# A change to a kernel

A Trainium2 kernel in Tile for eight cores. Each change is traced through the code before it is run; then its result is given, and at the end why.

## The inputs

From the reference program:

~~~python
D_MODEL = 1024
BATCH = 1
SEQ = 512
DEPTH = 2
HEAD_DIM = 64
FOX_HEADS = 8
NSA_HEADS = 8
NSA_KV_GROUPS = 2
NSA_GROUP_SIZE = NSA_HEADS // NSA_KV_GROUPS
CMP_BLOCK = 32
CMP_STRIDE = 16
SLC_BLOCK = 64
N_SELECT = 16
WINDOW = 512
Q_BLOCK = 128
POOL_WINDOWS = (2, 4, 8, 16)
POOL_GROUP = D_MODEL // len(POOL_WINDOWS)
FFN_HIDDEN = -(-8 * D_MODEL // (3 * 256)) * 256
RMS_EPS = 1e-6
NEG_INF = -1e30
BIG = 1e30
N_EVEN = (DEPTH + 1) // 2
N_ODD = DEPTH // 2
MIX_WIDTH = (FOX_HEADS + NSA_HEADS) * HEAD_DIM
KV_DIM = NSA_KV_GROUPS * HEAD_DIM
IN_SIZES = (FOX_HEADS * HEAD_DIM, FOX_HEADS * HEAD_DIM, FOX_HEADS * HEAD_DIM, FOX_HEADS,
            NSA_HEADS * HEAD_DIM, KV_DIM, KV_DIM, KV_DIM, KV_DIM, KV_DIM, KV_DIM, 3 * NSA_HEADS)
IN_COLS = sum(IN_SIZES)
kernel_name = "fox_nsa_pool_hybrid_trunk"
_drawn_inputs = setup_float32
def setup_float32(seed: int = 0) -> dict:
    key = jax.random.key(0)
    ks = jax.random.split(key, 13)
    f32 = jnp.float32
    dh = HEAD_DIM
    x = jax.random.normal(ks[0], (BATCH, SEQ, D_MODEL), f32)
    norm_g = 1.0 + 0.05 * jax.random.normal(ks[1], (DEPTH, 4, D_MODEL), f32)
    attn_w_in = jax.random.normal(ks[2], (N_EVEN, D_MODEL, IN_COLS), f32) * D_MODEL ** -0.5
    fox_b_f = jax.random.uniform(ks[3], (N_EVEN, FOX_HEADS), f32, 1.0, 4.0)
    nsa_cmp_pe = 0.1 * jax.random.normal(ks[4], (N_EVEN, 2, CMP_BLOCK, dh), f32)
    nsa_cmp_w1 = jax.random.normal(ks[5], (N_EVEN, 2, CMP_BLOCK * dh, dh), f32) * (CMP_BLOCK * dh) ** -0.5
    nsa_cmp_w2 = jax.random.normal(ks[6], (N_EVEN, 2, dh, dh), f32) * dh ** -0.5
    attn_w_out = jax.random.normal(ks[7], (N_EVEN, MIX_WIDTH, D_MODEL), f32) * MIX_WIDTH ** -0.5
    pool_w = jax.random.normal(ks[8], (N_ODD, len(POOL_WINDOWS), POOL_GROUP, POOL_GROUP), f32) * POOL_GROUP ** -0.5
    pool_scale = 1.0 + 0.1 * jax.random.normal(ks[9], (N_ODD, D_MODEL), f32)
    ffn_w_gate = jax.random.normal(ks[10], (DEPTH, D_MODEL, FFN_HIDDEN), f32) * D_MODEL ** -0.5
    ffn_w_up = jax.random.normal(ks[11], (DEPTH, D_MODEL, FFN_HIDDEN), f32) * D_MODEL ** -0.5
    ffn_w_down = jax.random.normal(ks[12], (DEPTH, FFN_HIDDEN, D_MODEL), f32) * FFN_HIDDEN ** -0.5
    return {"x": x, "norm_g": norm_g, "attn_w_in": attn_w_in, "fox_b_f": fox_b_f,
            "nsa_cmp_pe": nsa_cmp_pe, "nsa_cmp_w1": nsa_cmp_w1, "nsa_cmp_w2": nsa_cmp_w2,
            "attn_w_out": attn_w_out, "pool_w": pool_w, "pool_scale": pool_scale,
            "ffn_w_gate": ffn_w_gate, "ffn_w_up": ffn_w_up, "ffn_w_down": ffn_w_down}
def setup_float32(seed=0):
    import zlib
    import numpy as np
    out = dict(_drawn_inputs(seed))
    spreads = {}
    factors = {}
    for name, (base, spread) in spreads.items():
        noise = np.random.default_rng([zlib.crc32(name.encode()), seed]).standard_normal(out[name].shape)
        drawn = base * np.exp(spread * noise) if base else spread * noise
        out[name] = __import__('jax').numpy.asarray(drawn.astype(out[name].dtype))
    for name, factor in factors.items():
        out[name] = (out[name] * factor).astype(out[name].dtype)
    return out
def setup_inputs():
    return {k: jnp.asarray(v).astype(jnp.bfloat16) for k, v in setup_float32(0).items()}
~~~

## The kernel

This version passes the check below.

~~~python
import contextlib
import numpy as np
import ml_dtypes
from concourse import bass, mybir
from concourse.libnrt import (PhysicalAddress, get_dma_mask_from_physical, logical_to_physical_core_id)
BF = mybir.dt.bfloat16
F32 = mybir.dt.float32
A = mybir.AluOpType
ACT = mybir.ActivationFunctionType
AX = mybir.AxisListType
D = 1024
EPS = 1e-6
NEG = -1e30
def input_shard_spec():
    return {
        "ffn_w_gate": (None, None, "hbm"),
        "ffn_w_up": (None, None, "hbm"),
        "ffn_w_down": (None, "hbm", None),
    }
def _consts():
    bf = ml_dtypes.bfloat16
    p = np.arange(128)
    ident = (p[:, None] == p[None, :]).astype(np.float32)
    mask_s = np.where(p[None, :] <= p[:, None], 0.0, NEG).astype(np.float32)
    tri = (p[:, None] <= p[None, :]).astype(np.float32)
    ones = np.ones((128, 384), np.float32)
    t = np.arange(512)
    n = np.arange(32)
    cm_s = np.where((t[:, None] >= 16 * n[None, :] + 31) & (n[None, :] < 31), 0.0, NEG).astype(np.float32)
    cm_s = cm_s.reshape(4, 128, 32).transpose(1, 0, 2).reshape(128, 128)
    c1 = np.concatenate([ident, mask_s], axis=1).astype(bf)
    c2 = np.concatenate([tri, ones, cm_s], axis=1).astype(bf)
    qx = np.zeros((64, 512), np.float32)
    qx[0] = 1.0
    qx[32] = 1.0
    kx = np.zeros((8, 64, 512 + 512 + 512 + 128), np.float32)
    for r in range(8):
        s = 2.0 ** (-(r + 1.0))
        kx[r, :, 0:512] = qx
        b = (s * t).astype(np.float32)
        hi = b.astype(bf).astype(np.float32)
        for o in (512, 1024):
            kx[r, 0, o:o + 512] = hi
            kx[r, 32, o:o + 512] = b - hi
        b = (s * (16 * n[:31] + 31)).astype(np.float32)
        hi = b.astype(bf).astype(np.float32)
        kx[r, 0, 1536:1567] = hi
        kx[r, 32, 1536:1567] = b - hi
    band = np.zeros((8, 128, 4, 128), np.float32)
    halo = np.zeros((8, 16, 4, 128), np.float32)
    for r in range(8):
        g = r // 2
        for wi, w in enumerate((2, 4, 8, 16)):
            for i in range(128):
                cnt = min(g * 128 + i + 1, w)
                for d in range(w):
                    j = i - d
                    if j >= 0:
                        band[r, j, wi, i] += 1.0 / cnt
                    elif g > 0:
                        halo[r, 16 + j, wi, i] += 1.0 / cnt
                band[r, i, wi, i] -= 1.0
    return (c1, c2, qx.astype(bf), kx.astype(bf), band.astype(bf).reshape(8, 128, 512),
            halo.astype(bf).reshape(8, 16, 512))
class _InOrder:
    def __init__(self, tc, eng):
        self._tc, self._eng, self._last = tc, eng, None
    def __getattr__(self, name):
        fn = getattr(self._eng, name)
        def call(*a, **k):
            with (self._tc.issue_after(self._last.ins) if self._last is not None else contextlib.nullcontext()):
                self._last = fn(*a, **k)
            return self._last
        return call
def _route(arm, rank_from, rank_to, limit):
    base = arm.logical - arm.logical % 8
    src = logical_to_physical_core_id(base + rank_from, arm.node_id_4, trn_type="TRN2")
    dst = logical_to_physical_core_id(base + rank_to, arm.node_id_4, trn_type="TRN2")
    full = get_dma_mask_from_physical(src, dst)
    mask, cnt = 0, 0
    for e in range(16):
        if full >> e & 1 and cnt < limit:
            mask |= 1 << e
            cnt += 1
    assert cnt == limit, (cnt, limit, hex(full))
    pa = PhysicalAddress.from_phys(dst)
    return pa.pnc, pa.rid, mask
def kernel(tc, ins, outs):
    nc = tc.nc
    V, S, G, T = nc.vector, nc.scalar, nc.gpsimd, nc.tensor
    x, win = ins["x"][0], ins["attn_w_in"][0]
    ng = ins["norm_g"]
    out = outs[0][0]
    c1, c2, qx, kx, band, halo = _consts()
    d_c1 = nc.inline_tensor(c1, name="c_1")
    d_c2 = nc.inline_tensor(c2, name="c_2")
    d_qx = nc.inline_tensor(qx, name="c_qx")
    d_kx = nc.inline_tensor(kx, name="c_kx")
    d_band = nc.inline_tensor(band, name="c_band")
    d_halo = nc.inline_tensor(halo, name="c_halo")
    groups = [list(range(8))]
    with contextlib.ExitStack() as es:
        P = es.enter_context(tc.sbuf_pool(name="sb", bufs=1))
        W = es.enter_context(tc.sbuf_pool(name="wk", bufs=2))
        H = es.enter_context(tc.sbuf_pool(name="hp", bufs=2))
        p1es = contextlib.ExitStack()
        P1 = p1es.enter_context(tc.sbuf_pool(name="p1", bufs=1))
        W1 = p1es.enter_context(tc.sbuf_pool(name="w1p", bufs=2))
        PS = es.enter_context(tc.psum_pool(name="ps", bufs=8))
        def ps(dt=F32, w=512):
            return PS.tile([128, w], dt, name="ps", tag="ps")
        last, hold = [], []
        def dma(**kw):
            with (after(last[0]) if last else contextlib.nullcontext()):
                last[:] = [nc.sync.dma_start(**kw)]
            if hold:
                tc.add_manual_dep(last[0].ins, hold.pop().ins.name,
                                  mybir.DependencyInfo(mybir.DependencyClass.Sync, mybir.DependencyReason.DATA),
                                  reason="bulk loads stay behind an exchange")
        def gate(inst):
            hold[:] = [inst]
        def after(inst):
            return tc.issue_after(inst.ins)
        xs = P1.tile([128, 4, D], BF, name="xs", tag="xs")
        wi = P1.tile([128, 8, 356], BF, name="wi")
        winr = win.rearrange("(k p) c -> p k c", p=128)
        def ldw(c0, src, n):
            dma(out=wi[:, :, c0:c0 + n], in_=winr[:, :, bass.ds(src, n)])
        cb = P.tile([128, 256], BF, name="cb")
        gr = P1.tile([64, 128], BF, name="gr")
        pe = P1.tile([32, 2, 64], BF, name="pe")
        dma(out=cb[:], in_=d_c1[:, :])
        for t in range(4):
            dma(out=xs[:, t, :], in_=x[t * 128:(t + 1) * 128, :])
            if t == 0:
                dma(out=gr[:], in_=ng.rearrange("l i (k p) -> (l i k) p", p=128))
            if t == 3:
                dma(out=pe[:], in_=ins["nsa_cmp_pe"][0].rearrange("k s d -> s k d"))
        c2t = P1.tile([128, 640], BF, name="c2t")
        q_f = P1.tile([128, 512], BF, name="q_f")
        pid = nc.sync.partition_id()
        grp4 = nc.s_assert_within(pid >> 2, 0, 1)
        grp2 = nc.s_assert_within(pid >> 1, 0, 3)
        top2 = nc.s_assert_within((pid + 2) >> 3, 0, 1)
        h64 = pid * 64
        ldw(0, nc.s_assert_within(h64 + top2 * 128 + 2056, 2056, 2632), 64)
        ldw(64, h64 + 1544, 64)
        ldw(256, h64 + 1024, 64)
        ldw(320, nc.s_assert_within(pid * 32 + grp4 * 128 + 2440, 2440, 2792), 32)
        ldw(352, pid + 1536, 1)
        ldw(353, pid * 3 + 2824, 3)
        ldw(128, h64, 64)
        ldw(192, h64 + 512, 64)
        kn = P1.tile([128, 1664], BF, name="kn")
        bfx = P1.tile([128, 1], BF, name="bfx")
        dma(out=bfx[:], in_=ins["fox_b_f"][0:1, bass.ds(pid, 1)].partition_broadcast(128).rearrange("p a b -> p (a b)"))
        w1 = P1.tile([128, 32, 128], BF, name="w1")
        w2 = P1.tile([128, 192], BF, name="w2")
        G.memset(w2[:], 0.0)
        G.memset(w1[:], 0.0)
        ident = cb[:, 0:128]
        mask_s = cb[:, 128:256]
        triones = c2t[:, 0:512]
        cm_s = c2t[:, 512:640]
        q_n, k_s, k_w, k_c = kn[:, 0:512], kn[:, 512:1024], kn[:, 1024:1536], kn[:, 1536:1664]
        xo = P.tile([128, D], BF, name="xo")
        wo = P.tile([128, 8, D], BF, name="wo")
        gb = P.tile([128, 5, D], BF, name="gb")
        def ldg(k, src):
            dma(out=gb[:, k, :], in_=src.partition_broadcast(128))
        wg = [P.tile([128, 8, 1408], BF, name="wg0", tag="wga"), None]
        wu = [P.tile([128, 8, 1408], BF, name="wu0"), None]
        wd = [P.tile([128, 11, D], BF, name="wd0"), None]
        wp = P.tile([128, 8, 256], BF, name="wp")
        bd = P.tile([128, 4, 128], BF, name="bd")
        hb = P.tile([16, 4, 128], BF, name="hb")
        cgs = [(0, 512), (512, 512), (1024, 384)]
        FFNW = {"g": (wg, "ffn_w_gate"), "u": (wu, "ffn_w_up")}
        def ldgu(l, cg, which="gu", ks=(0, 4)):
            c0, n = cgs[cg]
            for wn in which:
                w, src = FFNW[wn]
                for k in ks:
                    dma(out=w[l][:, k:k + 4, c0:c0 + n],
                        in_=ins[src][l, k * 128:(k + 4) * 128, c0:c0 + n].rearrange("(k p) c -> p k c", p=128))
        def ldd(l):
            for c0 in (0, 512):
                for k in range(0, 11, 4):
                    n = min(4, 11 - k)
                    dma(out=wd[l][:, k:k + n, c0:c0 + 512],
                        in_=ins["ffn_w_down"][l, k * 128:(k + n) * 128, c0:c0 + 512].rearrange("(k p) c -> p k c", p=128))
        wz = P.tile([128, 512], BF, name="wz")
        V.memset(wz[:], 0.0)
        mhalf = P.tile([128, 4], F32, name="mhalf")
        G.memset(mhalf[:], -0.5)
        va = P1.tile([128, 4, 3, 65], BF, name="va")
        G.memset(va[:], 1.0)
        vc_aug = P1.tile([128, 65], BF, name="vc_aug")
        V.memset(vc_aug[:], 1.0)
        fin = P.tile([128, 3, D], BF, name="fin")
        gg = P1.tile([128, 3, 4], F32, name="gg")
        V.memset(fin[:], 0.0)
        hg = P1.tile([128, 128], BF, name="hg")
        G.memset(hg[:], 0.0)
        neg1 = P1.tile([128, 128], BF, name="neg1")
        G.memset(neg1[:], -1.0)
        eA = P.tile([128, 8, 512], BF, name="eA")
        eB = P.tile([128, 8, 128], BF, name="eB")
        a2r = P.tile([128, 8, 128], BF, name="a2r")
        rcv = [P.tile([128, D], BF, name=f"rcv{l}") for l in range(2)]
        hal = P.tile([16, D], BF, name="hal")
        cc = es.enter_context(tc.collective(replica_groups=groups, shared_outs=[eA[64:128, :, :], eB[:], a2r[:], rcv[0][:], rcv[1][:], hal[:], fin[:]], sems=12))
        def warm(n, dep=None):
            pw = ps()
            for _ in range(n):
                T.matmul(pw[:], lhsT=wz[:, 0:128] if dep is None else dep, rhs=wz[:], start=True, stop=True)
        S.preload_act_table_set("natural_log_exp_and_others")
        warm(6)
        ss = P1.tile([128, 4], F32, name="ss")
        rs = P1.tile([128, 4], F32, name="rs")
        gT = P.tile([128, 64], F32, name="gT")
        uT = P1.tile([128, 8, 512], BF, name="uT", tag="uT")
        pg_ = ps(BF, 1024)
        ptp = ps(BF)
        T.transpose(pg_[:, 0:64], gr[:], ident[0:64, 0:64])
        V.tensor_copy(gT[:], pg_[:, 0:64])
        idf = P.tile([128, 128], F32, name="idf")
        V.tensor_copy(idf[:], ident)
        sq = []
        for t in range(4):
            jk = P1.tile([128, D], BF, name="jk", tag="jk")
            with (after(sq[-1]) if sq else contextlib.nullcontext()):
                sq.append(S.activation(out=jk[:], in_=xs[:, t, :], func=ACT.Square, scale=1.0 / 32.0, accum_out=ss[:, t:t + 1]))
        for t in range(4):
            pt = ps(BF, 1024)
            nk = 5 if t == 3 else 8
            for k in range(nk):
                T.transpose(pt[:, k * 128:(k + 1) * 128], xs[:, t, k * 128:(k + 1) * 128], ident)
            if t == 3:
                pt2 = ps(BF, 1024)
                for k in range(nk, 8):
                    T.transpose(pt2[:, k * 128:(k + 1) * 128], xs[:, t, k * 128:(k + 1) * 128], ident)
            if t == 3:
                T.transpose(ptp[:, 0:32], pe[:].rearrange("p a b -> p (a b)"), ident[0:32, 0:32])
            warm((1, 1, 2, 0)[t])
            V.tensor_tensor(uT[:, 0:nk, t * 128:(t + 1) * 128], pt[:, 0:nk * 128].rearrange("p (a b) -> p a b", a=nk),
                            gT[:, 0:nk].unsqueeze(2).to_broadcast([128, nk, 128]), A.mult)
            with after(sq[3]):
                for k in range(nk, 8):
                    last_act = S.activation(out=uT[:, k, t * 128:(t + 1) * 128], in_=pt2[:, k * 128:(k + 1) * 128], func=ACT.Copy, scale=gT[:, k:k + 1])
        prev = None
        rp = P1.tile([128, 2, 4], BF, name="rp")
        for (c0, c1_) in ((0, 2), (2, 3), (3, 4)):
            with (after(prev) if prev else contextlib.nullcontext()):
                prev = G.tensor_scalar(ss[:, c0:c1_], ss[:, c0:c1_], EPS, None, A.add)
            with after(prev):
                prev = G.tensor_tensor(rs[:, c0:c1_], ss[:, c0:c1_], mhalf[:, c0:c1_], A.pow)
            with after(prev):
                prev = G.tensor_copy(rp[:, 0, c0:c1_], rs[:, c0:c1_])
            with after(prev):
                prev = G.tensor_tensor(rp[:, 1, c0:c1_], rs[:, c0:c1_], rp[:, 0, c0:c1_], A.subtract)
        k_f = P1.tile([128, 512], BF, name="k_f")
        c_t = P1.tile([128, 544], BF, name="c_t")
        V, S, T = _InOrder(tc, nc.vector), _InOrder(tc, nc.scalar), _InOrder(tc, nc.tensor)
        rsb = P1.tile([128, 512], F32, name="rsb")
        prs = [ps(), ps()]
        pk = [ps(), ps()]
        KP = [(0, 256), (256, 256)]
        aS = P1.tile([128, 512], BF, name="aS")
        bS = P1.tile([128, 4, 32], BF, name="bS")
        for c, (c0, n) in enumerate(KP):
            def row(t):
                for h in range(2):
                    T.matmul(prs[c][:, t * 128:(t + 1) * 128], lhsT=rp[:, h, t:t + 1].to_broadcast([128, 128]), rhs=ident, start=h == 0, stop=h == 1)
            row(2 * c)
            if c == 0:
                row(1)
            for k in range(8):
                T.matmul(pk[c][:, 0:n], lhsT=wi[:, k, 0:128], rhs=uT[:, k, c0:c0 + n], start=k == 0, stop=k == 7)
            if c == 1:
                row(3)
            with (after(last_act) if c == 0 else contextlib.nullcontext()):
                S.copy(out=rsb[:, c0:c0 + n], in_=prs[c][:, c0:c0 + n])
            i_aS = V.tensor_tensor(aS[64:128, c0:c0 + n], pk[c][0:64, 0:n], rsb[0:64, c0:c0 + n], A.mult)
        inc = cc.remote_dma_broadcast_einops(eA[64:128, :, :], aS[64:128, :], remote_sem=cc.sems[10], repeat="R p f -> S p R f")
        dma(out=kn[0:64, :], in_=d_kx[bass.ds(pid, 1), :, :].rearrange("o p c -> p (o c)"))
        gate(i_aS)
        dma(out=c2t[:], in_=d_c2[:, :])
        dma(out=q_f[64:128, :], in_=d_qx[:, :])
        for kv in range(2):
            dma(out=w1[kv * 64:(kv + 1) * 64, :, kv * 64:(kv + 1) * 64],
                in_=ins["nsa_cmp_w1"][0, kv].rearrange("(s d) o -> d s o", d=64))
        dma(out=w2[0:64, 64:128], in_=ins["nsa_cmp_w2"][0, 0])
        dma(out=w2[64:128, 128:192], in_=ins["nsa_cmp_w2"][0, 1])
        zz = P1.tile([128, 4, 4], F32, name="zz")
        pv = ps()
        pv3 = pv[:, 0:400].rearrange("p (t c) -> p t c", t=4)
        for t in range(4):
            for k in range(8):
                T.matmul(pv[:, t * 100:t * 100 + 100], lhsT=uT[:, k, t * 128:(t + 1) * 128], rhs=wi[:, k, 256:356], start=k == 0, stop=k == 7)
        for c, (c0, n) in enumerate(KP):
            V.scalar_tensor_tensor(q_n[64:128, c0:c0 + n], pk[c][64:128, 0:n], 0.125, rsb[64:128, c0:c0 + n], A.mult, A.mult)
        V.tensor_tensor(zz[:], pv3[:, :, 96:100], rs[:].unsqueeze(2).to_broadcast([128, 4, 4]), A.mult)
        V.tensor_tensor(bS[:], pv3[:, :, 64:96], rs[:].unsqueeze(2).to_broadcast([128, 4, 32]), A.mult)
        inc2 = cc.remote_dma_broadcast_einops(eB[:], bS[:].rearrange("p a b -> p (a b)"), remote_sem=cc.sems[11], repeat="R p f -> S p R f")
        z0 = P1.tile([128, 4], F32, name="z0")
        V.tensor_scalar(z0[:], zz[:, :, 0], bfx[:, 0:1], None, A.add)
        az = P1.tile([128, 4], F32, name="az")
        V.scalar_tensor_tensor(az[:], z0[:], -1.0, z0[:], A.mult, A.max)
        S.activation(out=az[:], in_=az[:], func=ACT.Exp, scale=-1.0)
        S.activation(out=az[:], in_=az[:], func=ACT.Ln, bias=1.0)
        V.tensor_scalar(gg[:].rearrange("p b t -> p t b"), zz[:, :, 1:4], -1.0, 80.0, A.mult, A.min)
        S.activation(out=gg[:], in_=gg[:], func=ACT.Exp)
        for t in range(4):
            S.activation(out=va[:, t, 0, 0:64], in_=pv3[:, t, 0:64], func=ACT.Copy, scale=rs[:, t:t + 1])
        pq = ps()
        def g2(k):
            T.matmul(pq[:], lhsT=wi[:, k, 128:256], rhs=uT[:, k, :], start=k == 0, stop=k == 7)
        for k in range(5):
            g2(k)
        lf = P1.tile([128, 4], F32, name="lf")
        lh = P1.tile([128, 2, 4], BF, name="lh")
        V.tensor_copy(out=c_t[:, 512:544], in_=ptp[:, 0:32])
        gv = nc.s_assert_within(nc.vector.partition_id() >> 2, 0, 1)
        gp = nc.s_assert_within(nc.gpsimd.partition_id() >> 2, 0, 1)
        cc.wait_inc(cc.sems[10], inc, acquire=[eA[64:128, :, :]])
        def slot(k):
            return eA[64:128, bass.ds(gv + k, 1), :].rearrange("p o f -> p (o f)")
        V.tensor_copy(k_s[64:128, :], slot(4))
        V.scalar_tensor_tensor(lf[:], z0[:], 0.0, az[:], A.min, A.subtract)
        V.tensor_scalar(lh[:, 0, :], lf[:], -1.0, None, A.mult)
        V.scalar_tensor_tensor(lh[:, 1, :], lf[:], -1.0, lh[:, 0, :], A.mult, A.subtract)
        V.tensor_scalar(gg[:], gg[:], 1.0, None, A.add)
        G = _InOrder(tc, nc.gpsimd)
        i_kw = G.tensor_copy(k_w[64:128, :], eA[64:128, bass.ds(gp + 6, 1), :].rearrange("p o f -> p (o f)"))
        gate(i_kw)
        for hf in range(2):
            dma(out=wo[hf * 64:(hf + 1) * 64, :, :],
                in_=ins["attn_w_out"][0, hf * 512:(hf + 1) * 512, :].rearrange("(r d) c -> d r c", d=64))
        dma(out=xo[:], in_=x[bass.ds(grp2 * 128, 128), :])
        ldg(0, ng[0, 1])
        ldgu(0, 0)
        cc.wait_inc(cc.sems[11], inc2, acquire=[eB[:]])
        for hf in range(2):
            G.tensor_copy(c_t[hf * 64:(hf + 1) * 64, 0:512], eA[64:128, bass.ds(gp + 2 * hf, 1), :].rearrange("p o f -> p (o f)"))
        for vi in range(2):
            G.tensor_copy(va[:, :, 1 + vi, 0:64].rearrange("p t (s c) -> p s t c", s=2),
                          eB[:, bass.ds(gp * 2 + 4 * vi, 2), :].rearrange("p s (t c) -> p s t c", t=4))
        nm = P1.tile([128, 4, 4], F32, name="nm")
        OFF = (0, 128, 384, 768)
        pb = P1.tile([128, 4096], BF, name="pb", tag="xs")
        pTa = P1.tile([128, 4096], BF, name="pTa", tag="uT")
        def s_one(a, q, k, qt):
            n = (qt + 1) * 128
            pp = ps()
            T.matmul(pp[:, 0:n], lhsT=q[:, qt * 128:n], rhs=k[:, 0:n], start=True, stop=False)
            T.matmul(pp[:, qt * 128:n], lhsT=ident, rhs=mask_s, start=False, stop=True)
            V.tensor_reduce(out=nm[:, a, qt:qt + 1], in_=pp[:, 0:n], axis=AX.X, op=A.max, negate=True)
            S.activation(out=pb[:, a * 1280 + OFF[qt]:a * 1280 + OFF[qt] + n], in_=pp[:, 0:n], func=ACT.Exp, bias=nm[:, a, qt:qt + 1])
        def t_pass(a, gi, on_vector=False):
            c0, n = ((0, 768), (768, 512))[gi]
            pt = ps(BF, 1024)
            for c in range(0, n, 128):
                T.transpose(pt[:, c:c + 128], pb[:, a * 1280 + c0 + c:a * 1280 + c0 + c + 128], ident)
            (V.tensor_copy if on_vector else S.copy)(out=pTa[:, a * 1280 + c0:a * 1280 + c0 + n], in_=pt[:, 0:n])
        a2s = P.tile([128, 8, 128], BF, name="a2s", tag="snd")
        ot = P1.tile([128, 4, 128], BF, name="ot")
        oacc = P1.tile([128, 4, 64], F32, name="oacc")
        pTc = P1.tile([32, 512], BF, name="pTc")
        def branch(a, vcol, gate, last):
            po = ps()
            pv3 = po[:, 0:260].rearrange("p (t c) -> p t c", t=4)
            for qt in range(4):
                if a == 3:
                    T.matmul(po[:, qt * 65:qt * 65 + 65], lhsT=pTc[:, qt * 128:(qt + 1) * 128], rhs=vc_aug[0:32, :], start=True, stop=True)
                    continue
                for kt in range(qt + 1):
                    T.matmul(po[:, qt * 65:qt * 65 + 65], lhsT=pTa[:, a * 1280 + OFF[qt] + kt * 128:a * 1280 + OFF[qt] + kt * 128 + 128], rhs=va[:, kt, vcol, :],
                             start=kt == 0, stop=kt == qt)
            rq = P1.tile([128, 4], F32, name=f"rq{a}")
            if gate is None:
                V.tensor_scalar(rq[:], po[:, 64:260:65], 1e-30, None, A.max)
            else:
                V.scalar_tensor_tensor(rq[:], po[:, 64:260:65], 1e-30, gg[:, gate, :], A.max, A.mult)
            V.reciprocal(rq[:], rq[:])
            rb = rq[:].unsqueeze(2).to_broadcast([128, 4, 64])
            if a == 0:
                V.tensor_tensor(ot[:, :, 0:64], pv3[:, :, 0:64], rb, A.mult)
            elif a == 1:
                V.tensor_tensor(oacc[:], pv3[:, :, 0:64], rb, A.mult)
            else:
                for qt in range(4):
                    V.scalar_tensor_tensor(ot[:, qt, 64:128] if last else oacc[:, qt, :], pv3[:, qt, 0:64], rq[:, qt:qt + 1], oacc[:, qt, :], A.mult, A.add)
        for qt in range(4):
            s_one(1, q_n, k_s, qt)
        for k in range(5, 8):
            g2(k)
        pc = ps()
        for h in range(2):
            for t in range(4):
                T.matmul(pc[:, t * 128:512], lhsT=lh[:, h, t:t + 1].to_broadcast([128, 128]), rhs=triones[:, 0:512 - t * 128],
                         start=h == 0 and t == 0, stop=h == 1 and t == 3)
        S.copy(out=k_f[64:128, :], in_=pc[64:128, :])
        V.scalar_tensor_tensor(q_f[0:64, :], pq[0:64, :], 0.125, rsb[0:64, :], A.mult, A.mult)
        V.tensor_tensor(k_f[0:64, :], pq[64:128, :], rsb[64:128, :], A.mult)
        s_one(2, q_n, k_w, 0)
        s_one(2, q_n, k_w, 1)
        T.matmul(pc[:], lhsT=neg1[64:65, :], rhs=k_f[64:65, :], start=False, stop=True, skip_group_check=True)
        S.copy(out=k_f[96:128, :], in_=pc[96:128, :])
        s_one(2, q_n, k_w, 2)
        s_one(2, q_n, k_w, 3)
        t_pass(1, 0)
        pkv = ps()
        for s in range(32):
            T.matmul(pkv[:, 0:33], lhsT=w1[:, s, :], rhs=c_t[:, s:s + 513:16], start=s == 0, stop=s == 31)
        hb1 = P1.tile([128, 1], F32, name="hb1")
        hcv = P1.tile([128, 31], F32, name="hcv")
        c2_ = P1.tile([128, 31], F32, name="c2_")
        V.tensor_copy(hb1[:], pkv[:, 32:33])
        V.tensor_scalar(hcv[:], pkv[:, 0:31], hb1[:, 0:1], None, A.add)
        s_one(0, q_f, k_f, 3)
        V.scalar_tensor_tensor(c2_[:], hcv[:], 0.044715, hcv[:], A.mult, A.mult)
        t_pass(1, 1)
        s_one(0, q_f, k_f, 2)
        V.scalar_tensor_tensor(c2_[:], c2_[:], 1.0, hcv[:], A.add, A.mult)
        s_one(0, q_f, k_f, 1)
        V.tensor_scalar(c2_[:], c2_[:], -1.5957691216057308, 80.0, A.mult, A.min)
        S.activation(out=c2_[:], in_=c2_[:], func=ACT.Exp)
        s_one(0, q_f, k_f, 0)
        V.tensor_scalar(c2_[:], c2_[:], 1.0, None, A.add)
        V.reciprocal(c2_[:], c2_[:])
        V.tensor_tensor(hg[:, 0:31], c2_[:], hcv[:], A.mult)
        t_pass(2, 1, True)
        t_pass(2, 0, True)
        pkc = ps()
        T.matmul(pkc[:, 0:128], lhsT=w2[:, 0:128], rhs=hg[:], start=True, stop=True)
        T.matmul(pkc[:, 128:192], lhsT=hg[:], rhs=w2[:, 128:192], start=True, stop=True)
        S.copy(out=k_c[64:128, :], in_=pkc[64:128, 0:128])
        S.copy(out=vc_aug[:, 0:64], in_=pkc[:, 128:192])
        branch(1, 1, 1, False)
        t_pass(0, 1)
        t_pass(0, 0)
        pp = ps()
        for qt in range(4):
            T.matmul(pp[:, qt * 32:qt * 32 + 32], lhsT=q_n[:, qt * 128:(qt + 1) * 128], rhs=k_c[:, 0:32], start=True, stop=False)
            T.matmul(pp[:, qt * 32:qt * 32 + 32], lhsT=ident, rhs=cm_s[:, qt * 32:qt * 32 + 32], start=False, stop=True)
        V.tensor_reduce(out=nm[:, 3, :], in_=pp[:, 0:128].rearrange("p (a b) -> p a b", a=4), axis=AX.X, op=A.max, negate=True)
        V.tensor_scalar(nm[:, 3, :], nm[:, 3, :], 1e29, None, A.min)
        sc = P1.tile([128, 4, 32], F32, name="sc")
        V.tensor_tensor(sc[:], pp[:, 0:128].rearrange("p (a b) -> p a b", a=4), nm[:, 3, :].unsqueeze(2).to_broadcast([128, 4, 32]), A.add)
        pc_ = P1.tile([128, 4, 32], BF, name="pc_")
        S.activation(out=pc_[:], in_=sc[:], func=ACT.Exp)
        branch(2, 2, 2, False)
        pt = ps(BF)
        for qt in range(4):
            T.transpose(pt[0:32, qt * 128:(qt + 1) * 128], pc_[:, qt, :], ident)
        S.copy(out=pTc[:], in_=pt[0:32, 0:512])
        branch(0, 0, None, False)
        branch(3, None, 0, True)
        warm(4)
        pt = ps(BF)
        pt2 = ps(BF)
        for qt in range(4):
            T.transpose((pt, pt2)[qt // 2][:, (qt % 2) * 128:(qt % 2 + 1) * 128], ot[:, qt, :], ident)
        a2v = a2s[:].rearrange("p (q d) f -> p q d f", d=2)
        for hf, pp in ((0, pt), (1, pt2)):
            src = pp[:, 0:256].rearrange("p (q f) -> p q f", q=2).unsqueeze(2).to_broadcast([128, 2, 2, 128])
            i_a2 = V.tensor_copy(a2v[:, hf * 2:hf * 2 + 2, :, :], src)
        gate(i_a2)
        warm(5)
        V, S, G, T = nc.vector, nc.scalar, nc.gpsimd, nc.tensor
        inc = cc.remote_dma_broadcast_einops(a2r[:], a2s[:], remote_sem=cc.sems[0], rearrange="R p S f -> S p R f")
        cc.wait_inc(cc.sems[0], inc, acquire=[a2r[:]])
        wsil = P.tile([128, 1], F32, name="wsil")
        S.activation(out=wsil[:], in_=a2s[:, 7, 0:1], func=ACT.Silu)
        p1es.close()
        P2 = es.enter_context(tc.sbuf_pool(name="p2", bufs=1, reuse_waits="tile"))
        wg[1] = P2.tile([128, 8, 1408], BF, name="wg1")
        wu[1] = P2.tile([128, 8, 1408], BF, name="wu1")
        PIECES = [(0, 512), (512, 384), (896, 128)]
        POOLP = [(0, 512), (512, 256), (768, 256)]
        def pieces():
            return [ps() for _ in PIECES]
        def sumsq(src, n, sq):
            jk = W.tile([128, 512], BF, name="jk2")
            return S.activation(out=jk[:, 0:n], in_=src, func=ACT.Square, scale=1.0 / 32.0, accum_out=sq)
        i_r2 = []
        def post_norm(pm, gk, res, ce, name, eps=EPS, early=False, first=None, PIECES=PIECES):
            sm = W.tile([128, 3, 3], F32, name="sm")
            mg = W.tile([128, D], F32, name="mg", bufs=1)
            e1 = W.tile([128, 2], F32, name="e1")
            r1 = W.tile([128, 1], F32, name="r1")
            def nul():
                return contextlib.nullcontext()
            def seq(prev, f):
                with (after(prev) if prev is not None else nul()):
                    return f()
            def mul(i):
                c0, n = PIECES[i]
                return V.tensor_tensor(mg[:, c0:c0 + n], pm[i][:, 0:n], gb[:, gk, c0:c0 + n], A.mult)
            def dot(i, k):
                c0, n = PIECES[i]
                jf = W.tile([128, 512], BF, name="jf")
                return V.tensor_tensor_reduce(out=jf[:, 0:n], in0=mg[:, c0:c0 + n], in1=(mg if k == 1 else res)[:, c0:c0 + n],
                                              scale=(1.0 if k == 1 else 2.0) / D, scalar=0.0,
                                              op0=A.mult, op1=A.add, accum_out=sm[:, k, i:i + 1])
            def sqr(i, k):
                c0, n = PIECES[i]
                return sumsq(pm[i][:, 0:n] if k == 0 else mg[:, c0:c0 + n], n, sm[:, k, i:i + 1])
            a, v = None, first
            for what in ("m0", "s00", "m1", "s10", "d02", "s20", "m2", "s01", "d12", "s11", "d22", "d21"):
                p = [int(c) for c in what[1:]]
                if what[0] == "s":
                    a = seq(a, lambda: sqr(*p))
                else:
                    v = seq(v, lambda: mul(*p) if what[0] == "m" else dot(*p))
            G.tensor_scalar(e1[:, 0:1], sm[:, 0, 0:1], sm[:, 0, 1:2], eps, A.add, A.add)
            G.tensor_scalar(e1[:, 1:2], sm[:, 0, 2:3], e1[:, 0:1], None, A.add)
            G.tensor_tensor(r1[:], e1[:, 1:2], mhalf[:, 0:1], A.pow)
            ab = W.tile([128, 2], F32, name="ab")
            tq = W.tile([128, 1], F32, name="tq")
            c2 = W.tile([128, 1], F32, name="c2")
            r2 = W.tile([128, 1], F32, name="r2")
            ec = W.tile([128, 1], F32, name="ec")
            h = H.tile([128, D], BF, name=name, tag="h")
            def res_add(i):
                c0, n = PIECES[i]
                return V.scalar_tensor_tensor(h[:, c0:c0 + n], mg[:, c0:c0 + n], r1[:, 0:1], res[:, c0:c0 + n], A.mult, A.add)
            small = [lambda: V.tensor_reduce(out=ab[:], in_=sm[:, 1:3, :], axis=AX.X, op=A.add),
                     lambda: V.scalar_tensor_tensor(tq[:], ab[:, 0:1], r1[:, 0:1], ab[:, 1:2], A.mult, A.add),
                     lambda: V.scalar_tensor_tensor(c2[:], tq[:], r1[:, 0:1], ce[:], A.mult, A.add),
                     lambda: V.tensor_scalar(c2[:], c2[:], EPS, None, A.max)]
            big = [lambda: res_add(0), lambda: res_add(1), lambda: res_add(2)]
            for f in ([small[0], small[1], big[0], small[2], small[3], big[1], big[2]] if early else big):
                v = seq(v, f)
            def finish():
                vv = v
                if not early:
                    for f in small:
                        vv = seq(vv, f)
                i_r2[:] = [G.tensor_tensor(r2[:], c2[:], mhalf[:, 0:1], A.pow)]
                G.tensor_scalar(ec[:], c2[:], EPS, None, A.mult)
            if early:
                finish()
            return h, r2, c2, ec, v, finish
        def transposed(h, gi, name, prev):
            uu = P.tile([128, 8, 128], BF, name=name, tag="uu")
            for c in range(4):
                pt = ps(BF)
                for k in range(2):
                    T.transpose(pt[:, k * 128:(k + 1) * 128], h[:, (c * 2 + k) * 128:(c * 2 + k + 1) * 128], ident)
                if c >= 2:
                    with after(prev):
                        prev = V.tensor_tensor(uu[:, c * 2:c * 2 + 2, :], pt[:, 0:256].rearrange("p (a b) -> p a b", a=2),
                                               gT[:, gi * 8 + c * 2:gi * 8 + c * 2 + 2].unsqueeze(2).to_broadcast([128, 2, 128]), A.mult)
                else:
                    for k in range(2):
                        S.activation(out=uu[:, c * 2 + k, :], in_=pt[:, k * 128:(k + 1) * 128], func=ACT.Copy,
                                     scale=gT[:, gi * 8 + c * 2 + k:gi * 8 + c * 2 + k + 1])
            return uu, prev
        def send(dst, src, sem, to, engines=16):
            for arm in tc.SwitchCoreId([mybir.EngineType.Pool], n=128):
                r = arm.logical % 8
                pnc, rid, mask = _route(arm, r, to(r), engines)
                cc.remote_dma(dst, src, remote_sem=sem, pid=pnc, routing_id=rid, dma_engine_mask=mask)
        def ffn(l, uu, r2, sems, name):
            rr = P.tile([128, 128], F32, name=name + "r", tag="rr")
            hT = P.tile([128, 11, 128], BF, name=name, tag="hT")
            for c0 in range(0, 11, 4):
                n = min(4, 11 - c0)
                pg, pu = ps(), ps()
                for (pp_, ww) in ((pg, wg[l]), (pu, wu[l])):
                    for i in range(n):
                        for k in range(8):
                            T.matmul(pp_[:, i * 128:(i + 1) * 128], lhsT=ww[:, k, (c0 + i) * 128:(c0 + i + 1) * 128],
                                     rhs=uu[:, k, :], start=k == 0, stop=k == 7)
                if c0 == 0:
                    pr = ps()
                    T.matmul(pr[:, 0:128], lhsT=r2[:].to_broadcast([128, 128]), rhs=idf[:], start=True, stop=True)
                    S.copy(out=rr[:], in_=pr[:, 0:128])
                sg = W.tile([128, 512], BF, name="sg")
                V.tensor_tensor(sg[:, 0:n * 128].rearrange("p (a b) -> p a b", a=n), pg[:, 0:n * 128].rearrange("p (a b) -> p a b", a=n),
                                rr[:].unsqueeze(1).to_broadcast([128, n, 128]), A.mult)
                S.activation(out=sg[:, 0:n * 128], in_=sg[:, 0:n * 128], func=ACT.Silu)
                hi = V.tensor_tensor(hT[:, c0:c0 + n, :].rearrange("p a b -> p (a b)"), pu[:, 0:n * 128], sg[:, 0:n * 128], A.mult)
            if l == 0:
                for k in range(8):
                    with after(hi):
                        hi = V.tensor_tensor(wp[:, k, :], wp[:, k, :], gb[:, 4, (k // 2) * 256:(k // 2 + 1) * 256], A.mult)
            snd = P.tile([128, D], BF, name=name + "s", tag="snd")
            pd = pieces()
            def fold(c):
                c0, n = PIECES[c]
                cc.wait_inc(sems[c], 16, acquire=[rcv[l][:, c0:c0 + n]])
                return T.matmul(pd[c][:, 0:n], lhsT=ident, rhs=rcv[l][:, c0:c0 + n], start=False, stop=True, skip_group_check=True)
            mm = None
            for c, (c0, n) in enumerate(PIECES):
                for i in range(11):
                    with (after(mm) if mm is not None else contextlib.nullcontext()):
                        mm = T.matmul(pd[c][:, 0:n], lhsT=hT[:, i, :], rhs=wd[l][:, i, c0:c0 + n], start=i == 0, stop=i == 10)
                if c == 2:
                    with after(mm):
                        fold(0)
                pre = (V.tensor_copy if c == 2 else S.copy)(snd[:, c0:c0 + n], pd[c][:, 0:n])
                send(rcv[l][:, c0:c0 + n], snd[:, c0:c0 + n], sems[c], lambda r: r ^ 1)
            op = fold(1)
            fold(2)
            if l == 0:
                warm(9)
            return pd, pre, op
        ce0 = W.tile([128, 2], F32, name="ce0")
        sumsq(xo[:, 0:512], 512, ce0[:, 0:1])
        sumsq(xo[:, 512:1024], 512, ce0[:, 1:2])
        V.tensor_scalar(ce0[:, 0:1], ce0[:, 0:1], ce0[:, 1:2], EPS, A.add, A.add)
        pm = pieces()
        for c, (c0, n) in enumerate(PIECES):
            for r in range(8):
                T.matmul(pm[c][:, 0:n], lhsT=a2r[:, r, :], rhs=wo[:, r, c0:c0 + n], start=r == 0, stop=r == 7)
        warm(6)
        ldgu(0, 1)
        ldgu(0, 2)
        ldg(4, ins["pool_scale"][0])
        dma(out=wp[:], in_=ins["pool_w"][0].rearrange("g (k p) d -> p (g k) d", p=128))
        ldd(0)
        dma(out=bd[:].rearrange("p a b -> p (a b)"), in_=d_band[bass.ds(pid, 1), :, :].rearrange("o p c -> p (o c)"))
        dma(out=hb[:].rearrange("p a b -> p (a b)"), in_=d_halo[bass.ds(pid, 1), :, :].rearrange("o p c -> p (o c)"))
        ldg(1, ng[0, 3])
        h1, r2, ce, ec, v, fini = post_norm(pm, 0, xo, ce0[:, 0:1], "h1")
        uu, v = transposed(h1, 2, "uu1", v)
        fini()
        pd, pre, op = ffn(0, uu, r2, cc.sems[1:4], "hT0")
        gate(op)
        ldgu(1, 0, "g")
        ldgu(1, 0, "u", (0,))
        h2, r2, ce, ec, v, fini = post_norm(pd, 1, h1, ce, "h2", ec[:, 0:1], True, first=pre)
        uh = P.tile([128, D], BF, name="uh", tag="u")
        with tc.high_priority(offset=100):
            gate(uhi := V.tensor_scalar(uh[96:128, :], h2[96:128, :], r2[96:128, 0:1], None, A.mult))
        send(hal[:], uh[112:128, :], cc.sems[4], lambda r: (r + 2) % 8, 4)
        with after(uhi):
            V.tensor_scalar(bd[:], bd[:], r2[:, 0:1], None, A.mult)
        cc.wait_inc(cc.sems[4], 4, acquire=[hal[:]])
        wd[1] = P.tile([128, 11, D], BF, name="wd1", tag="wga")
        plT = P.tile([128, 8, 128], BF, name="plT", tag="uu")
        ppl = [ps(), ps()]
        for c in range(2):
            for i in range(4):
                k = c * 4 + i
                T.matmul(ppl[c][:, i * 128:(i + 1) * 128], lhsT=h2[:, k * 128:(k + 1) * 128], rhs=bd[:, k // 2, :], start=i == 0, stop=False)
        for c in range(2):
            for i in range(4):
                k = c * 4 + i
                op = T.matmul(ppl[c][:, i * 128:(i + 1) * 128], lhsT=hal[:, k * 128:(k + 1) * 128], rhs=hb[:, k // 2, :], start=False, stop=i == 3)
            for o in (0, 2):
                k = c * 4 + o
                if o == 0:
                    V.tensor_tensor(plT[:, k:k + 2, :], ppl[c][:, 0:256].rearrange("p (a b) -> p a b", a=2),
                                    gT[:, 32 + k:34 + k].unsqueeze(2).to_broadcast([128, 2, 128]), A.mult)
                else:
                    for kk in (k, k + 1):
                        S.activation(out=plT[:, kk, :], in_=ppl[c][:, (kk % 4) * 128:(kk % 4 + 1) * 128], func=ACT.Copy, scale=gT[:, 32 + kk:33 + kk])
        ldg(2, ng[1, 1])
        ldgu(1, 0, "u", (4,))
        ldgu(1, 1)
        ldgu(1, 2)
        ldd(1)
        ldg(3, ng[1, 3])
        py = pieces()
        for g in range(4):
            o = py[(0, 0, 1, 2)[g]][:, 256:512] if g == 1 else py[(0, 0, 1, 2)[g]][:, 0:256]
            for kk in range(2):
                T.matmul(o, lhsT=plT[:, 2 * g + kk, :], rhs=wp[:, 2 * g + kk, :],
                         start=kk == 0, stop=kk == 1)
        warm(8)
        h3, r2, ce, ec, v, fini = post_norm(py, 2, h2, ce, "h3", PIECES=POOLP)
        uu, v = transposed(h3, 6, "uu3", v)
        fini()
        pd, pre, op = ffn(1, uu, r2, cc.sems[5:8], "hT1")
        sm = W.tile([128, 3, 3], F32, name="sm")
        mg = W.tile([128, D], F32, name="mg", bufs=1)
        e1 = W.tile([128, 2], F32, name="e1")
        for i, (c0, n) in enumerate(PIECES):
            sumsq(pd[i][:, 0:n], n, sm[:, 0, i:i + 1])
            V.tensor_tensor(mg[:, c0:c0 + n], pd[i][:, 0:n], gb[:, 3, c0:c0 + n], A.mult)
            if i == 1:
                V.tensor_scalar(e1[:, 0:1], sm[:, 0, 0:1], sm[:, 0, 1:2], ec[:, 0:1], A.add, A.add)
            if i == 2:
                V.tensor_scalar(e1[:, 1:2], sm[:, 0, 2:3], e1[:, 0:1], None, A.add)
        r1 = W.tile([128, 1], F32, name="r1")
        G.tensor_tensor(r1[:], e1[:, 1:2], mhalf[:, 0:1], A.pow)
        h4 = P.tile([128, 2, 512], BF, name="h4", tag="u")
        od = nc.s_assert_within(nc.vector.partition_id() & 1, 0, 1) * 512
        for c in range(2):
            off = od if c == 0 else 512 - od
            V.scalar_tensor_tensor(h4[:, c, :], mg[:, bass.ds(off, 512)], r1[:, 0:1], h3[:, bass.ds(off, 512)], A.mult, A.add)
        for arm in tc.SwitchCoreId([mybir.EngineType.Pool], n=128):
            r = arm.logical % 8
            if r >= 2:
                pnc, rid, mask = _route(arm, r, 0, 8)
                c = (r % 2) * 512
                cc.remote_dma(fin[:, r // 2 - 1, c:c + 512], h4[:, 0, :], remote_sem=cc.sems[8 + r % 2], pid=pnc, routing_id=rid, dma_engine_mask=mask)
            if r == 0:
                cc.wait_inc(cc.sems[8], 24, acquire=[fin[:, :, 0:512]])
                cc.wait_inc(cc.sems[9], 24, acquire=[fin[:, :, 512:1024]])
        with tc.If(pid == 0):
            for c in range(2):
                nc.sync.dma_start(out=out[0:128, c * 512:(c + 1) * 512], in_=h4[:, c, :])
            for c in range(2):
                nc.sync.dma_start(out=out[128:512, c * 512:(c + 1) * 512].rearrange("(g p) c -> p g c", p=128), in_=fin[:, :, c * 512:(c + 1) * 512])
~~~

## The check

Each version is built for the chip and then run in the instruction-level simulator with its race detector on. The run must end, and the outputs must be finite and agree with the reference within bounds. A version can fail by a data race, a semaphore race, a deadlock, NaN or inf, wrong values, a read of memory that it has not written, or a refusal by the build. The simulator fills memory that was never written with NaN and refuses most reads of bytes that still belong to an earlier tile. Tile gives a tile its slot at its first write; tiles of one tag take their slots in the order in which the code first writes them, while other ready work may be reordered; a deadlock over slots is found when the kernel is built.

## Change 1, to the kernel above

~~~diff
--- before.py
+++ after.py
@@ -133,6 +133,7 @@
         for t in range(4):
             dma(out=xs[:, t, :], in_=x[t * 128:(t + 1) * 128, :])
             if t == 0:
+                x0 = last[0]
                 dma(out=gr[:], in_=ng.rearrange("l i (k p) -> (l i k) p", p=128))
             if t == 3:
                 dma(out=pe[:], in_=ins["nsa_cmp_pe"][0].rearrange("k s d -> s k d"))
@@ -143,8 +144,14 @@
         grp2 = nc.s_assert_within(pid >> 1, 0, 3)
         top2 = nc.s_assert_within((pid + 2) >> 3, 0, 1)
         h64 = pid * 64
-        ldw(0, nc.s_assert_within(h64 + top2 * 128 + 2056, 2056, 2632), 64)
-        ldw(64, h64 + 1544, 64)
+        pa = nc.scalar.partition_id()
+        pa64 = pa * 64
+        ptop = nc.s_assert_within((pa + 2) >> 3, 0, 1)
+        for c0, src in ((0, nc.s_assert_within(pa64 + ptop * 128 + 2056, 2056, 2632)), (64, pa64 + 1544)):
+            i_w = nc.scalar.dma_start(out=wi[:, :, c0:c0 + 64], in_=winr[:, :, bass.ds(src, 64)])
+            tc.add_manual_dep(i_w.ins, x0.ins.name,
+                              mybir.DependencyInfo(mybir.DependencyClass.Sync, mybir.DependencyReason.DATA),
+                              reason="weights leave behind x")
         ldw(256, h64 + 1024, 64)
         ldw(320, nc.s_assert_within(pid * 32 + grp4 * 128 + 2440, 2440, 2792), 32)
         ldw(352, pid + 1536, 1)
@@ -277,8 +284,8 @@
                 row(1)
             for k in range(8):
                 T.matmul(pk[c][:, 0:n], lhsT=wi[:, k, 0:128], rhs=uT[:, k, c0:c0 + n], start=k == 0, stop=k == 7)
-            if c == 1:
-                row(3)
+                if c == 1 and k == 4:
+                    row(3)
             with (after(last_act) if c == 0 else contextlib.nullcontext()):
                 S.copy(out=rsb[:, c0:c0 + n], in_=prs[c][:, c0:c0 + n])
             i_aS = V.tensor_tensor(aS[64:128, c0:c0 + n], pk[c][0:64, 0:n], rsb[0:64, c0:c0 + n], A.mult)
@@ -357,22 +364,23 @@
             T.matmul(pp[:, qt * 128:n], lhsT=ident, rhs=mask_s, start=False, stop=True)
             V.tensor_reduce(out=nm[:, a, qt:qt + 1], in_=pp[:, 0:n], axis=AX.X, op=A.max, negate=True)
             S.activation(out=pb[:, a * 1280 + OFF[qt]:a * 1280 + OFF[qt] + n], in_=pp[:, 0:n], func=ACT.Exp, bias=nm[:, a, qt:qt + 1])
-        def t_pass(a, gi, on_vector=False):
+        def t_pass(a, gi, on_vector=False, later=False):
             c0, n = ((0, 768), (768, 512))[gi]
             pt = ps(BF, 1024)
             for c in range(0, n, 128):
                 T.transpose(pt[:, c:c + 128], pb[:, a * 1280 + c0 + c:a * 1280 + c0 + c + 128], ident)
-            (V.tensor_copy if on_vector else S.copy)(out=pTa[:, a * 1280 + c0:a * 1280 + c0 + n], in_=pt[:, 0:n])
+            ev = lambda: (V.tensor_copy if on_vector else S.copy)(out=pTa[:, a * 1280 + c0:a * 1280 + c0 + n], in_=pt[:, 0:n])
+            return ev if later else ev()
         a2s = P.tile([128, 8, 128], BF, name="a2s", tag="snd")
         ot = P1.tile([128, 4, 128], BF, name="ot")
         oacc = P1.tile([128, 4, 64], F32, name="oacc")
-        pTc = P1.tile([32, 512], BF, name="pTc")
+        pTc = P1.tile([128, 128], BF, name="pTc")
         def branch(a, vcol, gate, last):
             po = ps()
             pv3 = po[:, 0:260].rearrange("p (t c) -> p t c", t=4)
             for qt in range(4):
                 if a == 3:
-                    T.matmul(po[:, qt * 65:qt * 65 + 65], lhsT=pTc[:, qt * 128:(qt + 1) * 128], rhs=vc_aug[0:32, :], start=True, stop=True)
+                    T.matmul(po[:, qt * 65:qt * 65 + 65], lhsT=pTc[qt * 32:qt * 32 + 32, :], rhs=vc_aug[qt * 32:qt * 32 + 32, :], start=True, stop=True)
                     continue
                 for kt in range(qt + 1):
                     T.matmul(po[:, qt * 65:qt * 65 + 65], lhsT=pTa[:, a * 1280 + OFF[qt] + kt * 128:a * 1280 + OFF[qt] + kt * 128 + 128], rhs=va[:, kt, vcol, :],
@@ -409,7 +417,7 @@
         S.copy(out=k_f[96:128, :], in_=pc[96:128, :])
         s_one(2, q_n, k_w, 2)
         s_one(2, q_n, k_w, 3)
-        t_pass(1, 0)
+        t_pass(1, 0, True)
         pkv = ps()
         for s in range(32):
             T.matmul(pkv[:, 0:33], lhsT=w1[:, s, :], rhs=c_t[:, s:s + 513:16], start=s == 0, stop=s == 31)
@@ -427,19 +435,20 @@
         V.tensor_scalar(c2_[:], c2_[:], -1.5957691216057308, 80.0, A.mult, A.min)
         S.activation(out=c2_[:], in_=c2_[:], func=ACT.Exp)
         s_one(0, q_f, k_f, 0)
+        t_pass(2, 1, True)
+        ev = t_pass(2, 0, True, True)
         V.tensor_scalar(c2_[:], c2_[:], 1.0, None, A.add)
         V.reciprocal(c2_[:], c2_[:])
-        V.tensor_tensor(hg[:, 0:31], c2_[:], hcv[:], A.mult)
-        t_pass(2, 1, True)
-        t_pass(2, 0, True)
+        V.tensor_tensor(hg[:].rearrange("p (r n) -> p r n", r=4)[:, :, 0:31], c2_[:].unsqueeze(1).to_broadcast([128, 4, 31]),
+                        hcv[:].unsqueeze(1).to_broadcast([128, 4, 31]), A.mult)
+        ev()
+        branch(1, 1, 1, False)
         pkc = ps()
         T.matmul(pkc[:, 0:128], lhsT=w2[:, 0:128], rhs=hg[:], start=True, stop=True)
         T.matmul(pkc[:, 128:192], lhsT=hg[:], rhs=w2[:, 128:192], start=True, stop=True)
         S.copy(out=k_c[64:128, :], in_=pkc[64:128, 0:128])
         S.copy(out=vc_aug[:, 0:64], in_=pkc[:, 128:192])
-        branch(1, 1, 1, False)
         t_pass(0, 1)
-        t_pass(0, 0)
         pp = ps()
         for qt in range(4):
             T.matmul(pp[:, qt * 32:qt * 32 + 32], lhsT=q_n[:, qt * 128:(qt + 1) * 128], rhs=k_c[:, 0:32], start=True, stop=False)
@@ -448,14 +457,14 @@
         V.tensor_scalar(nm[:, 3, :], nm[:, 3, :], 1e29, None, A.min)
         sc = P1.tile([128, 4, 32], F32, name="sc")
         V.tensor_tensor(sc[:], pp[:, 0:128].rearrange("p (a b) -> p a b", a=4), nm[:, 3, :].unsqueeze(2).to_broadcast([128, 4, 32]), A.add)
-        pc_ = P1.tile([128, 4, 32], BF, name="pc_")
-        S.activation(out=pc_[:], in_=sc[:], func=ACT.Exp)
+        pc_ = P1.tile([128, 128], BF, name="pc_")
+        t_pass(0, 0)
+        S.activation(out=pc_[:], in_=sc[:].rearrange("p a b -> p (a b)"), func=ACT.Exp)
         branch(2, 2, 2, False)
+        branch(0, 0, None, False)
         pt = ps(BF)
-        for qt in range(4):
-            T.transpose(pt[0:32, qt * 128:(qt + 1) * 128], pc_[:, qt, :], ident)
-        S.copy(out=pTc[:], in_=pt[0:32, 0:512])
-        branch(0, 0, None, False)
+        T.transpose(pt[:, 0:128], pc_[:], ident)
+        S.copy(out=pTc[:], in_=pt[:, 0:128])
         branch(3, None, 0, True)
         warm(4)
         pt = ps(BF)
~~~

### Trace

1. The hunks, in order.
   - `x0 = last[0]` names the `xs[:, 0, :]` load.
   - Two `wi` loads (columns 0:64 and 64:128) move to the scalar queue, with a manual dependency on `x0`.
   - `row(3)` moves inside the k loop at c=1, k=4 (banks `prs[1]` and `pk[1]`).
   - `t_pass` gains `later`.
   - `pTc` goes from [32,512] to [128,128], and branch 3 slices `pTc` and `vc_aug` at partitions qt*32.
   - `t_pass(1, 0)` evacuates on V.
   - `t_pass(2, …)` moves up, with one evacuation deferred, and `hg` is written four times over.
   - `branch(1)` precedes `pkc`; `t_pass(0, 0)` moves after `pp`.
   - `pc_` becomes flat, with one transpose in place of four; `branch(0)` moves ahead of it.

2. Do the scalar loads fetch the right columns, with order to readers? For rank 0: `pa64 + ptop*128 + 2056` = 2056. For rank 5, (5+2)>>3 = 0 gives 2376. For rank 7, 448+128+2056 = 2632, the assert's bound. These match the removed expression, computed on the issuing engine's own registers. Widths are 64, landing at `c0` 0 and 64; the other `ldw` calls cover 128:356, so no bytes overlap. The reads `wi[:, k, 0:128]` are tracked by Tile. The argument order of `add_manual_dep` is the one in `dma`: later instruction, then the earlier one's name. `x0` depends on neither load, so no cycle arises. At t==0, `last[0]` is the `xs` load because the assignment precedes the `gr` load. Closed.

3. Does `row(3)` in the middle of a group disturb `pk[1]`? Its two matmuls write `prs[1][:, 384:512]`, and the open group is in `pk[1]`, another tile and hence another bank. The start flag clears bits in `prs[1]`'s bank only, where row(2)'s columns 256:384 have already received both their matmuls. `rp[:, :, 3]` comes from GpSimd, which needs `ss` and the constant `mhalf`. `S.copy` of columns 256:512 still follows in code. This closes.

4. Is `hg` complete and legal? The view p r n with r=4 has n=32; the write covers n 0:31, so columns 31, 63, 95 and 127 keep zero from `G.memset(hg[:], 0.0)`. Both inputs are [128,31] broadcast over r and start at partition 0. `pkc[:, 0:128]` gives four copies of the compressed keys, and `pp` uses `k_c[:, 0:32]` only. `pkc[:, 128:192]` gives rows r*32+n equal for each r, copied to `vc_aug[:, 0:64]`; column 64 stays one from the memset. Row r*32+31 has zeros in 0:64, and its weight is exp of a -1e30 score, zero. Right.

5. Does the layout of `pTc` agree? `pc_[i, qt*32+n]` transposes to `pt[qt*32+n, i]`, so `pTc[qt*32:qt*32+32, :]` is query tile qt, keys by queries. Multiplied by `vc_aug[qt*32:qt*32+32, :]` it gives [128,65]. The old code gave the same numbers, so values hold if the matmuls themselves execute cleanly. Starts 0, 32, 64, 96 with K=32 are allowed row positions.

6. Can the reordering deadlock? `ev = t_pass(2, 0, True, True)` takes a slot at its first transpose and frees it at `ev()`; between them come only three V ops on `c2_` and `hg`, with no new `ps` tile. V waits there on the Exp of `c2_` on S, which is already issued ahead of `s_one(0, …, 0)`. T then runs branch(1), which needs `pTa` at a=1, evacuated earlier. `t_pass(0, 0)`'s copy is before the `pc_` Exp on S, and the Exp needs `sc` from V, which needs `pp` from T, all earlier in code. `branch(2)` needs `pTa` a=2 (`ev()` earlier); `branch(0)` needs both a=0 copies, earlier. Every wait points backwards, and a few slots are live against eight. No cycle.

7. What do branch 3's four matmuls do in PSUM? Before: `lhsT=pTc[:, qt*128:…]` always started at partition 0, so each used row tile 0. Now qt=0 uses partitions 0:32, qt=1 32:64, qt=2 64:96, qt=3 96:128. M is 128, so each writes all four quadrants. The outputs are `po[:, 0:65]`, `po[:, 65:130]`, `po[:, 130:195]`, `po[:, 195:260]`, all in one `ps` tile: byte 0 to 1040 of one 2 KiB bank.

8. Does anything order these four? T is `_InOrder`, whose `issue_after` adds NoSync edges on the same engine, so only queue order exists. The columns are disjoint, and no engine reads `po` between them; the first V read comes after the loop. Matmuls with distinct row groups run concurrently, with starts about 4 ns apart by the Trainium skill's page "TensorE: Matmul & The Clock Gate". Its page "PSUM — Partial Sum Buffer" states that different row tiles may not access one bank at the same time, that software must synchronise them, and that at 4 or more fp32 columns the collision error was raised. Here there are 65 columns per matmul. No wait separates qt=0 from qt=1, nor 1 from 2, nor 2 from 3. The question stays open as a fault: a bank conflict.

9. Could an existing matmul show that this is harmless? `hal` with K=16 follows K=128 matmuls into `ppl`, but a full-height matmul includes row group 0, so those two are not disjoint row tiles. `neg1[64:65, :]` into `pc` has an `S.copy` of `pc` and the `k_f` it produces between it and the earlier writes, so a semaphore chain stands there. Neither is the situation of step 8.

10. Remaining place: `t_pass(1, 0, True)` writes `pTa` 1280:2048 on V instead of S; V writes PSUM to SBUF legally, and branch(1)'s read is tracked. `sc` rearranged to [128,128] matches `pc_`. Nothing further.

11. Weighing: data values, slots and semaphores come out sound. The one fault is the four unsynchronised row tiles writing one bank in `branch(3, …)`, present on every schedule since only queue order lies between them. The forecast is a PSUM bank conflict reported as a race; the doubt is whether the check models concurrent row tiles.

Verdict before the run: it fails with a data race (chance of passing: 22 in 100).

### Result

The version failed with a data race.

~~~text
concourse.bass_interp.WorkerRaceCondition: Worker process crashed during simulation: 1 (exit code 1), 2 (exit code 1), 3 (exit code 1), 4 (exit code 1), 5 (exit code 1), 8 (exit code 1)
Worker 1 raised bass_rust.PsumBankConflict: PSUM bank conflict (core 0): PE WRITE(ps_691) and the earlier PE WRITE(ps_691) both use PSUM bank 0, partitions 0-31, and nothing orders them: the earlier instruction is PE instruction #490 and engine PE is only synchronized with PE instructions through #488. PSUM collision: two Tensor Engine matmuls from different row tiles (stationary operands at SBUF partitions 0 and 32, tiling mode 32x128) write the same PSUM bank quadrant (partitions 0-127 and 0-127) without ordering. The PE array runs different row tiles of one tiling mode concurrently; on trn2 [cut]
Prior Instruction I-692 :  PE Matmult out=[dt.float32@ps_691_set:[[512, 128], [1, 65]]] in=[dt.bfloat16@vc_aug_196_set:[[65, 32], [1, 65]], dt.bfloat16@pTc_455_set:[[128, 32], [1, 128]]] start_tensor_calc=True stop_tensor_calc=True tile_size=(32, 128) tile_position=(0, 0) ldweights=False  layer=timed_kernel
Current Instruction I-693 :  PE Matmult out=[dt.float32@ps_691_set+65:[[512, 128], [1, 65]]] in=[dt.bfloat16@vc_aug_196_set+2080:[[65, 32], [1, 65]], dt.bfloat16@pTc_455_set+4096:[[128, 32], [1, 128]]] start_tensor_calc=True stop_tensor_calc=True tile_size=(32, 128) tile_position=(32, 0) ldweights=False  layer=timed_kernel
Prior Instruction Traceback:
File "kernel.py", line 468, in kernel
branch(3, None, 0, True)
File "kernel.py", line 383, in branch
T.matmul(po[:, qt * 65:qt * 65 + 65], lhsT=pTc[qt * 32:qt * 32 + 32, :], rhs=vc_aug[qt * 32:qt * 32 + 32, :], start=True, stop=True)
File "kernel.py", line 72, in call
self._last = fn(*a, **k)
Current Instruction Traceback
~~~

## Trying a fix

Steps 7 and 8 found it: I-692 and I-693 are the `qt` 0 and 1 matmuls of `branch(3, …)`, row tiles at partitions 0 and 32, both in `ps_691`, bank 0. Each of the four row tiles needs its own PSUM tile.

~~~diff
--- before.py
+++ after.py
@@ -378,8 +378,9 @@
         def branch(a, vcol, gate, last):
             po = ps()
+            pos = [po] + [ps() for _ in range(3)] if a == 3 else [po] * 4
             pv3 = po[:, 0:260].rearrange("p (t c) -> p t c", t=4)
             for qt in range(4):
                 if a == 3:
-                    T.matmul(po[:, qt * 65:qt * 65 + 65], lhsT=pTc[qt * 32:qt * 32 + 32, :], rhs=vc_aug[qt * 32:qt * 32 + 32, :], start=True, stop=True)
+                    T.matmul(pos[qt][:, qt * 65:qt * 65 + 65], lhsT=pTc[qt * 32:qt * 32 + 32, :], rhs=vc_aug[qt * 32:qt * 32 + 32, :], start=True, stop=True)
                     continue
                 for kt in range(qt + 1):
@@ -387,5 +388,8 @@
                              start=kt == 0, stop=kt == qt)
             rq = P1.tile([128, 4], F32, name=f"rq{a}")
-            if gate is None:
+            if a == 3:
+                for qt in range(4):
+                    V.scalar_tensor_tensor(rq[:, qt:qt + 1], pos[qt][:, qt * 65 + 64:qt * 65 + 65], 1e-30, gg[:, gate, qt:qt + 1], A.max, A.mult)
+            elif gate is None:
                 V.tensor_scalar(rq[:], po[:, 64:260:65], 1e-30, None, A.max)
             else:
@@ -399,5 +403,5 @@
             else:
                 for qt in range(4):
-                    V.scalar_tensor_tensor(ot[:, qt, 64:128] if last else oacc[:, qt, :], pv3[:, qt, 0:64], rq[:, qt:qt + 1], oacc[:, qt, :], A.mult, A.add)
+                    V.scalar_tensor_tensor(ot[:, qt, 64:128] if last else oacc[:, qt, :], pos[qt][:, qt * 65:qt * 65 + 64], rq[:, qt:qt + 1], oacc[:, qt, :], A.mult, A.add)
         for qt in range(4):
             s_one(1, q_n, k_s, qt)
~~~

Four live tiles occupy four different banks, so no two row tiles share one. Columns and arithmetic stay as they were, with the denominators read one by one. Three more `ps` slots are taken; even with two earlier `po` tiles and `pt` live that makes seven of eight, and their releases wait only on earlier work. A later fault hidden by the abort is the main remaining risk. Chance of passing: 88 in 100.

The patched version passed the check.

The run confirms the patch: it passed, though it was not run on a chip. It cures the fault, since no two of the four row tiles now write one PSUM tile, and the matmuls need no added wait. It takes three more of the eight `ps` slots and splits one denominator read into four. All hunks ran together, so none is proven alone.

## Why change 1 failed

The deciding rule, in the Trainium skill's page "PSUM — Partial Sum Buffer": matmuls of different row tiles may not write one bank at the same time, and software must order them. In the passing kernel `pTc[:, qt * 128:(qt + 1) * 128]` and `vc_aug[0:32, :]` kept all four in row tile 0, where queue order is enough.

A chip would be harmed too: that page measured error 1004 at four or more fp32 columns, against 65 here.

The trace in hindsight. The forecast was right. Steps 7 and 8 decided it, and they hold. Step 2 tried ranks 0, 5 and 7 but not rank 6, the first where the switch is 1: 384 + 128 + 2056 = 2568, within the bound, so nothing changes. Step 11's doubt, whether the check models concurrent row tiles, is settled: it does. The patched version passed with the rest of the change in place, in line with steps 2 to 6.

To carry over. When a change moves small-K matmul operands to different start partitions (0, 32, 64, 96), check whether their outputs share a quadrant of a PSUM bank with no wait between the matmuls: queue order on the Tensor Engine does not separate different row tiles of one tiling mode, even with disjoint columns.
